# A change to a kernel

A Trainium2 kernel in Tile for eight cores. Each change is traced through the code before it is run; then its result is given, and at the end why.

## The inputs

From the reference program:

~~~python
D_MODEL = 1024
BATCH = 1
SEQ = 1024
DEPTH = 1
GLA_HEADS = 4
GLA_DK = 64
GLA_DV = 128
GLA_KEY = GLA_HEADS * GLA_DK
GLA_VAL = GLA_HEADS * GLA_DV
GLA_RANK = 16
GLA_TAU = 16.0
GLA_CHUNK = 64
SGU_HEADS = 4
SGU_CHUNK = 128
SGU_W = 512
SGU_DH = SGU_W // SGU_HEADS
CONV_GROUPS = 4
CONV_W = 512
CONV_K = 3
N_BRANCH = 3
D_FF = 2816
FFN_CONV_K = 3
EPS = 1e-6
IN_SPLITS = (GLA_KEY, GLA_KEY, GLA_VAL, GLA_VAL, GLA_RANK, SGU_W, SGU_W, CONV_W, CONV_W, CONV_W, N_BRANCH * D_MODEL)
IN_COLS = 2 * GLA_KEY + 2 * GLA_VAL + GLA_RANK + 2 * SGU_W + 3 * CONV_W + N_BRANCH * D_MODEL
kernel_name = 'hybrid_gla_sgu_shortconv_convffn'
_first_inputs = setup_float32
_narrow_inputs = setup_float32
~~~

The reference program's inputs, by name, type and shape, before any split over the cores:

~~~text
x: bfloat16 [1, 1024, 1024]
norm_mix: bfloat16 [1, 1024]
w_in: bfloat16 [1, 1024, 7184]
gla_w_alpha: bfloat16 [1, 16, 256]
gla_b_alpha: bfloat16 [1, 256]
gla_norm: bfloat16 [1, 512]
gla_w_out: bfloat16 [1, 512, 1024]
sgu_ln_g: bfloat16 [1, 512]
sgu_ln_b: bfloat16 [1, 512]
sgu_ws: bfloat16 [1, 4, 128, 128]
sgu_bs: bfloat16 [1, 4, 128]
sgu_w_out: bfloat16 [1, 512, 1024]
conv_w: bfloat16 [1, 3, 512]
conv_w_out: bfloat16 [1, 512, 1024]
w_o: bfloat16 [1, 1024, 1024]
norm_ffn: bfloat16 [1, 1024]
ffn_w_up: bfloat16 [1, 1024, 5632]
ffn_conv_w: bfloat16 [1, 3, 5632]
ffn_conv_b: bfloat16 [1, 5632]
ffn_w_down: bfloat16 [1, 2816, 1024]
norm_final: bfloat16 [1024]
~~~

## The kernel

This version passes the check below.

~~~python
import ml_dtypes
import numpy as np
import concourse.bass as bass
from concourse import mybir
from concourse.replica_groups import PhysicalAddress, get_dma_mask_from_physical, logical_to_physical_core_id
BF = mybir.dt.bfloat16
F32 = mybir.dt.float32
AF = mybir.ActivationFunctionType
ALU = mybir.AluOpType
AX = mybir.AxisListType
GROUPS = [list(range(8))]
EPS = 1e-6
DFF = 2816
XS = set("xt junk".split())
EARLY = set("""xoc wgt2 wgt1 wgt0 wvs wqk wsu wcc wcx wcb wg hT v_t gv_t a_t gjunk aT q_b k_b
k_s q_s k_e q_m kT scm mx u_b cc_b pcv t1 t2 t3 th sg vn x_b0 x_b1 x_b2""".split())
MID = set("x_g0 x_g1 x_g2 sta cs sp eb enb osq sgr".split())
LATE = set("wdn ub x_a cw cv mg sq h2 xn fj fo".split())
FC = 352
FT = (128, 128, 96)
def input_shard_spec():
    h = ("core_b", "hbm")
    return {
        "x": (None, "core_a", None),
        "gla_w_alpha": (None, None, h),
        "gla_b_alpha": (None, h),
        "gla_norm": (None, h),
        "sgu_ln_g": (None, h),
        "sgu_ln_b": (None, h),
        "sgu_ws": (None, h, None, None),
        "sgu_bs": (None, h, None),
        "conv_w": (None, None, h),
    }
def kernel(tc, ins, outs):
    nc = tc.nc
    V, S, P, T, G = nc.vector, nc.scalar, nc.gpsimd, nc.tensor, nc.sync
    x = ins["x"][0]
    w_in = ins["w_in"][0].rearrange("(k p) c -> p k c", p=128)
    out = outs[0][0]
    vpid = V.partition_id()
    vhf4 = V.snap((vpid // 4) * 4)
    vhd = V.snap(vpid % 4)
    with tc.sbuf_pool(name="sb", bufs=1) as sb, \
            tc.sbuf_pool(name="dy", bufs=1) as dy, \
            tc.psum_pool(name="pa", bufs=5) as pa, \
            tc.psum_pool(name="pb", bufs=3) as pb:
        offs = {}
        pos_x, pos_e, pos_m, pos_l = [0], [20480], [0], [0]
        def at(cnt, shape, dt, name):
            n = int(np.prod(shape[1:])) * (2 if dt == BF else 4)
            t = dy.tile(shape, dt, name=name, offset=cnt[0])
            offs[name] = cnt[0]
            cnt[0] += (n + 31) // 32 * 32
            return t
        def st(shape, dt, name):
            if name in XS:
                return at(pos_x, shape, dt, name)
            if name in EARLY:
                return at(pos_e, shape, dt, name)
            if name in MID:
                return at(pos_m, shape, dt, name)
            if name.rstrip("012345") in LATE:
                return at(pos_l, shape, dt, name)
            return sb.tile(shape, dt, name=name)
        def big(name):
            return pa.tile([128, 512], F32, name=name, tag="A")
        def sml(shape, dt, name):
            return pb.tile(shape, dt, name=name, tag="B")
        r_st = st([128, 8, 8], F32, "r_st")
        r_sm = st([128, 8, 130], BF, "r_sm")
        r_b = [st([128, 8, 64], BF, f"r_b{b}") for b in range(3)]
        r_g = [st([128, 8, 256 if b == 1 else 128], BF, f"r_g{b}") for b in range(3)]
        r_hh = [st([128, 4096], BF, f"r_hh{h}") for h in range(2)]
        r_h = [[r_hh[h][:, 2048 * q:2048 * q + 2048].rearrange("p (r f) -> p r f", r=8) for q in range(2)] for h in range(2)]
        r_a = [st([128, 8, 192], BF, f"r_a{h}") for h in range(2)]
        r_rs = [st([128, 8, 64], F32, f"r_rs{h}") for h in range(2)]
        r_o = [r_hh[0][:].rearrange("p (r f) -> p r f", r=8)]
        for g in range(2):
            r_o.append(r_hh[1][:, 2048 * g:2048 * g + 2048].rearrange("p (r f) -> p r f", r=8))
        shared = [r_st, r_sm, *r_b, *r_g, *r_hh, *r_rs, *r_a]
        scr = st([128, 4], F32, "scr")
        V.memset(scr[:], 1.0)
        ones = st([128, 128], BF, "ones")
        V.memset(ones[:], 1.0)
        eye = np.eye(128, dtype=np.float32)
        up = np.triu(np.ones((128, 128), np.float32))
        blk = up.copy()
        blk[0:64, 64:128] = 0
        cst_d = nc.inline_tensor(np.concatenate([eye, up, blk], 1).astype(ml_dtypes.bfloat16), name="cst_d")
        cst = st([128, 384], BF, "cst")
        nmx = st([128, 8], BF, "nmx")
        S.dma_start(out=cst[:], in_=cst_d[:, :])
        with nc.allow_non_contiguous_dma(reason="one column of scales"):
            S.dma_start(out=nmx[:], in_=ins["norm_mix"][0].rearrange("(k p) -> p k", p=128))
        ident, upper, cmask = cst[:, 0:128], cst[:, 128:256], cst[:, 256:384]
        S.activation(scr[:, 1:2], scr[:, 0:1], AF.Sqrt)
        wout = [st([128, 4, 1024], BF, f"wo_{b}") for b in range(3)]
        def wout_load(b, q):
            nme = ("gla_w_out", "sgu_w_out", "conv_w_out")[b]
            src = ins[nme][0].rearrange("(k p) c -> p k c", p=128)
            load(out=wout[b][:, 2 * q:2 * q + 2, :], in_=src[:, 2 * q:2 * q + 2, :])
        loads = []
        def load(**kw):
            d = G.dma_start(**kw)
            depth = 3 if len(loads) < 10 else 2
            if len(loads) >= depth:
                tc.add_manual_dep(d.ins, loads[-depth].ins.name, mybir.DependencyInfo(
                    mybir.DependencyClass.Sync, mybir.DependencyReason.DATA), reason="queue depth")
            loads.append(d)
            return d
        xt = st([128, 4, 1024], BF, "xt")
        for i in range(4):
            load(out=xt[:, i, :], in_=x[128 * i:128 * i + 128, :])
        pid = G.partition_id()
        hd = G.snap(pid % 4)
        wgt = [st([128, 8, 256], BF, f"wgt{b}") for b in range(3)]
        def wgt_load(b):
            load(out=wgt[b][:], in_=w_in[:, :, bass.ds(hd * 256 + 4112 + 1024 * b, 256)])
        def wload(name, off):
            t = st([128, 8, 128], BF, name)
            load(out=t[:], in_=w_in[:, :, bass.ds(hd * 128 + off, 128)])
            return t
        wgt_load(2)
        wvs = st([128, 8, 272], BF, "wvs")
        wqk = st([128, 8, 128], BF, "wqk")
        load(out=wvs[:, :, 0:128], in_=w_in[:, :, bass.ds(hd * 128 + 512, 128)])
        load(out=wvs[:, :, 128:256], in_=w_in[:, :, bass.ds(hd * 128 + 2064, 128)])
        load(out=wvs[:, :, 256:272], in_=w_in[:, :, 1536:1552])
        load(out=wqk[:, :, 0:64], in_=w_in[:, :, bass.ds(hd * 64, 64)])
        load(out=wqk[:, :, 64:128], in_=w_in[:, :, bass.ds(hd * 64 + 256, 64)])
        wcc = wload("wcc", 3088)
        wcx = wload("wcx", 3600)
        wcb = wload("wcb", 2576)
        wsu = wload("wsu", 1552)
        wg = wload("wg", 1024)
        xoc = st([128, 4, 256], BF, "xoc")
        load(out=xoc[:], in_=x.rearrange("(i p) c -> p i c", p=128)[:, :, bass.ds(hd * 256, 256)])
        wgt_load(1)
        wgt_load(0)
        hfm_d = nc.inline_tensor(np.repeat(np.array([0, 0, 0, 0, 1, 1, 1, 1], np.float32)[:, None], 128, 1), name="hfm_d")
        hfm = st([128, 1], F32, "hfm")
        load(out=hfm[:], in_=hfm_d[bass.ds(pid, 1), :].rearrange("a p -> p a"))
        for b in (1, 2, 0):
            for q in range(2):
                wout_load(b, q)
        wo = st([128, 8, 1024], BF, "wo")
        src = ins["w_o"][0].rearrange("(k p) c -> p k c", p=128)
        for q in range(4):
            load(out=wo[:, 2 * q:2 * q + 2, :], in_=src[:, 2 * q:2 * q + 2, :])
        gF = st([128, 512], BF, "gF")
        gQ = st([128, 256], BF, "gQ")
        pr_np = np.concatenate([np.tile(np.eye(m, dtype=np.float32), (128 // m, 128 // m)) for m in (64, 32)], 1)
        pair_d = nc.inline_tensor(pr_np, name="pair_d")
        pair = st([128, 256], F32, "pair")
        wup = st([128, 8, 704], BF, "wup")
        src = ins["ffn_w_up"][0].rearrange("(k p) c -> p k c", p=128)
        rmask = st([64, 8, 64], BF, "rmask")
        V.memset(rmask[:], 1.0)
        V.memset(rmask[:, :, 0:1], 0.0)
        ones8 = st([64, 8], F32, "ones8")
        V.memset(ones8[:], 1.0)
        mhalf = st([128, 4], F32, "mhalf")
        V.memset(mhalf[:], -0.5)
        s_e = st([128, 130], BF, "s_e")
        V.memset(s_e[64:128, 0:128], 0.0)
        with tc.collective(replica_groups=GROUPS, shared_outs=[t[:] for t in shared], sems=16) as cc, \
                tc.manual_schedule(engines={mybir.EngineType.PE, mybir.EngineType.Activation, mybir.EngineType.SP,
                                            mybir.EngineType.Pool, mybir.EngineType.DVE}):
            sems = list(cc.sems)
            def xchg(dst, src_ap, **kw):
                sem = sems.pop(0)
                inc = cc.remote_dma_broadcast_einops(dst, src_ap, remote_sem=sem, **kw)
                cc.wait_inc(sem, inc, acquire=[dst])
            kT = st([128, 4, 2, 64], BF, "kT")
            P.memset(kT[:], 0.0)
            wrm = sml([128, 512], F32, "wrm")
            for i in range(38):
                T.matmul(wrm[:, 0:128], ones[:], ones[:], start=(i == 0), stop=(i == 37))
            pm1 = st([32, 128], BF, "pm1")
            V.memset(pm1[:], 0.0)
            P.dma_start(out=pm1[8:9, :], in_=ins["gla_norm"][:, :])
            P.dma_start(out=pm1[9:10, 0:64], in_=ins["gla_b_alpha"][:, :])
            P.dma_start(out=pm1[10:13, :], in_=ins["conv_w"][0])
            wal = st([16, 64], BF, "wal")
            P.dma_start(out=wal[:], in_=ins["gla_w_alpha"][0])
            ws_t = st([128, 128], BF, "ws_t")
            P.dma_start(out=ws_t[:], in_=ins["sgu_ws"][0, 0])
            bs_t = st([1, 128], BF, "bs_t")
            P.dma_start(out=bs_t[:], in_=ins["sgu_bs"][0])
            P.dma_start(out=pm1[13:14, :], in_=ins["sgu_ln_g"][:, :])
            lnb = st([128, 128], BF, "lnb")
            P.dma_start(out=lnb[:], in_=ins["sgu_ln_b"][0].partition_broadcast(128))
            pm2 = st([32, 128], BF, "pm2")
            V.memset(pm2[:], 0.0)
            ppid = P.partition_id()
            P.dma_start(out=pm2[0:8, :], in_=ins["norm_ffn"][0].rearrange("(k p) -> k p", p=128))
            for gv in range(2):
                for j in range(3):
                    r0 = 8 + (gv * 3 + j) * 4
                    w = FT[j]
                    P.dma_start(out=pm2[r0:r0 + 3, 0:w],
                                in_=ins["ffn_conv_w"][0][:, bass.ds(ppid * FC + DFF * gv + 128 * j, w)])
                    P.dma_start(out=pm2[r0 + 3:r0 + 4, 0:w],
                                in_=ins["ffn_conv_b"][:, bass.ds(ppid * FC + DFF * gv + 128 * j, w)])
            ss = st([128, 4], F32, "ss")
            rs = st([128, 4], F32, "rs")
            junk = st([128, 1024], BF, "junk")
            hT = st([128, 8, 512], BF, "hT")
            dg = [st([128, 128], BF, f"dg{i}") for i in range(4)]
            nmf = st([128, 8], F32, "nmf")
            V.tensor_copy(nmf[:], nmx[:])
            for i in range(4):
                S.activation(junk[:], xt[:, i, :], AF.Square, accum_out=ss[:, i:i + 1])
                S.activation(rs[:, i:i + 1], ss[:, i:i + 1], AF.Sqrt, bias=EPS, scale=1.0 / 1024)
            pts = {}
            def root(i):
                V.reciprocal(rs[:, i:i + 1], rs[:, i:i + 1])
                V.tensor_scalar(dg[i][:], ident[:], rs[:, i:i + 1], None, ALU.mult)
            def xpose(i, warm):
                for q in range(2):
                    pt = pts[i, q] = big(f"pt{i}{q}")
                    for k in range(4):
                        T.matmul(pt[:, 128 * k:128 * k + 128], xt[:, i, 512 * q + 128 * k:512 * q + 128 * k + 128], dg[i][:],
                                 start=(k == 0), stop=(k == 3))
                for w in range(warm):
                    T.matmul(wrm[:, 0:128], ones[:], ones[:], start=(w == 0), stop=(w == warm - 1))
            def evac(i, q, eng):
                dst, pt = hT[:, 4 * q:4 * q + 4, 128 * i:128 * i + 128], pts[i, q]
                if eng == "V":
                    V.tensor_tensor(dst, pt[:].rearrange("p (a b) -> p a b", a=4),
                                    nmx[:, 4 * q:4 * q + 4].unsqueeze(2).to_broadcast([128, 4, 128]), ALU.mult)
                else:
                    for k in range(4):
                        S.activation(dst[:, k, :], pt[:, 128 * k:128 * k + 128], AF.Copy, scale=nmf[:, 4 * q + k:4 * q + k + 1])
            root(0)
            xpose(0, 5)
            evac(0, 0, "V")
            root(1)
            xpose(1, 5)
            evac(0, 1, "V")
            evac(1, 0, "V")
            root(2)
            xpose(2, 0)
            root(3)
            xpose(3, 0)
            evac(1, 1, "V")
            evac(2, 1, "S")
            evac(2, 0, "V")
            evac(3, 1, "S")
            evac(3, 0, "V")
            S.activation(scr[:, 2:3], scr[:, 0:1], AF.Gelu_apprx_tanh)
            def proj(name, w, lo=0, split=False, at=None):
                p = big(name)
                if split:
                    for t in range(2):
                        for k in range(8):
                            T.matmul(p[:, 256 * t:256 * t + 256], w[:, k, lo:lo + 128], hT[:, k, 256 * t:256 * t + 256],
                                     start=(t == 0 and k == 0), stop=(t == 1 and k == 7))
                    return p
                for k in range(8):
                    if at and at[0] == k:
                        at[1]()
                    T.matmul(p[:], w[:, k, lo:lo + 128], hT[:, k, :], start=(k == 0), stop=(k == 7))
                return p
            x_g = [None] * 3
            last = []
            def gates(b, mid=None):
                if b != 1:
                    x_g[b] = st([128, 8, 2, 64], BF, f"x_g{b}")
                for j in range(2):
                    p = proj(f"pg{b}{j}", wgt[b], 128 * j, split=(b == 2 and j == 0), at=mid[j] if mid else None)
                    w = S.activation(x_g[b][:, :, j, :], p[:].rearrange("p (s t) -> p s t", s=8), AF.Tanh, scale=0.5)
                last.append(w)
                xchg(r_g[b][:], x_g[b][:].rearrange("p s j t -> p s (j t)"), rearrange="R p S f -> S p R f")
            gates(2)
            pmp = sml([128, 32], BF, "pmp")
            T.transpose(pmp[:], pm1[:], ident[0:32, 0:32])
            prm = st([128, 32], F32, "prm")
            V.tensor_copy(prm[:], pmp[:])
            gnh = st([128, 1], F32, "gnh")
            V.tensor_scalar(gnh[:], prm[:, 8:9], 0.5, None, ALU.mult)
            nba = st([128, 1], F32, "nba")
            V.tensor_scalar(nba[:], prm[:, 9:10], -1.0, None, ALU.mult)
            pws = sml([128, 128], BF, "pws")
            T.transpose(pws[:], ws_t[:], ident[:])
            wsT = st([128, 128], BF, "wsT")
            V.tensor_tensor(wsT[:], pws[:], upper[:], ALU.mult)
            v_t = st([128, 4, 128], BF, "v_t")
            gv_t = st([128, 4, 128], BF, "gv_t")
            a_t = st([128, 4, 16], BF, "a_t")
            stt = st([128, 2, 4], F32, "stt")
            gjunk = st([128, 128], BF, "gjunk")
            for i in range(4):
                p = big(f"pv{i}")
                for k in range(8):
                    T.matmul(p[:, 0:272], hT[:, k, 128 * i:128 * i + 128], wvs[:, k, :], start=(k == 0), stop=(k == 7))
                V.tensor_copy(a_t[:, i, :], p[:, 256:272])
                V.tensor_copy(v_t[:, i, :], p[:, 0:128])
                S.activation(gv_t[:, i, :], p[:, 128:256], AF.Gelu_apprx_tanh, accum_out=stt[:, 0, i:i + 1])
                V.scalar_tensor_tensor(gjunk[:], gv_t[:, i, :], 1.0, gv_t[:, i, :], ALU.mult, ALU.mult,
                                       accum_out=stt[:, 1, i:i + 1])
            pr = sml([128, 128], F32, "pr")
            T.matmul(pr[:], lnb[:], wsT[:], start=True, stop=False)
            T.matmul(pr[:], ones[0:1, :], bs_t[:], start=False, stop=True)
            rmx = st([128, 128], F32, "rmx")
            V.tensor_copy(rmx[:], pr[:])
            xchg(r_st[:], stt[:].rearrange("p a b -> p (a b)"), repeat="R p f -> S p R f")
            pa_t = sml([16, 512], BF, "pa_t")
            for i in range(4):
                T.transpose(pa_t[:, 128 * i:128 * i + 128], a_t[:, i, :], ident[:])
            aT = st([16, 512], BF, "aT")
            V.tensor_copy(aT[:], pa_t[:])
            pqk = proj("pqk", wqk)
            pz = sml([64, 512], F32, "pz")
            T.matmul(pz[:], wal[:], aT[:], start=True, stop=True)
            sp = st([64, 512], F32, "sp")
            S.activation(sp[:], pz[:], AF.Softplus, bias=nba[0:64, :], scale=-1.0)
            q_b = st([64, 512], BF, "q_b")
            k_b = st([64, 512], BF, "k_b")
            V.tensor_copy(k_b[:], pqk[64:128, :])
            S.activation(q_b[:], pqk[0:64, :], AF.Copy, scale=0.125)
            S.activation(scr[:, 3:4], scr[:, 0:1], AF.Exp)
            cs = st([64, 8, 64], F32, "cs")
            V.tensor_tensor_scan(cs[:].rearrange("p a b -> p (a b)"), rmask[:].rearrange("p a b -> p (a b)"),
                                 sp[:], 0.0, ALU.mult, ALU.add)
            pcu = st([64, 9], F32, "pcu")
            V.memset(pcu[:, 0:1], 0.0)
            V.tensor_tensor_scan(pcu[:, 1:9], ones8[:], cs[:, :, 63], 0.0, ALU.mult, ALU.add)
            eb = st([64, 512], BF, "eb")
            enb = st([64, 512], BF, "enb")
            csf = cs[:].rearrange("p a b -> p (a b)")
            S.activation(enb[:], csf, AF.Exp, scale=1.0 / 16)
            dec = st([64, 8], F32, "dec")
            S.activation(dec[:], cs[:, :, 63], AF.Exp, scale=-1.0 / 16)
            S.activation(eb[:], csf, AF.Exp, scale=-1.0 / 16)
            pex = st([64, 8], F32, "pex")
            S.activation(pex[:], pcu[:, 0:8], AF.Exp, scale=-1.0 / 16)
            k_s = st([64, 8, 64], BF, "k_s")
            q_s = st([64, 8, 64], BF, "q_s")
            k_e = st([64, 8, 64], BF, "k_e")
            q_m = st([64, 8, 64], BF, "q_m")
            fl = lambda t: t[:].rearrange("p a b -> p (a b)")
            V.tensor_tensor(fl(k_s), k_b[:], enb[:], ALU.mult)
            V.tensor_tensor(k_e[:], k_s[:], dec[:].unsqueeze(2).to_broadcast([64, 8, 64]), ALU.mult)
            dez = st([64, 8], F32, "dez")
            V.memset(dez[:, 0:1], 0.0)
            V.tensor_copy(dez[:, 1:8], dec[:, 1:8])
            V.tensor_tensor(fl(q_s), q_b[:], eb[:], ALU.mult)
            dez_v = dy.tile([64, 64, 8], F32, name="dez_v", offset=offs["wvs"])
            P.tensor_copy(dez_v[:], dez[:].unsqueeze(1).to_broadcast([64, 64, 8]))
            pcc = proj("pcc", wcc)
            cc_b = st([128, 512], BF, "cc_b")
            S.activation(cc_b[:], pcc[:], AF.Copy)
            pcx = proj("pcx", wcx)
            pke = sml([128, 4, 64], BF, "pke")
            for i in range(4):
                T.transpose(pke[:, i, :], k_e[:, 2 * i:2 * i + 2, :].rearrange("p a b -> p (a b)"), ident[0:64, 0:64])
            for p in range(2):
                V.tensor_copy(kT[64 * p:64 * p + 64, :, p, :], pke[64 * p:64 * p + 64, :, :])
            psc = big("psc")
            for i in range(4):
                T.matmul(psc[:, 128 * i:128 * i + 128], k_s[:, 2 * i:2 * i + 2, :].rearrange("p a b -> p (a b)"),
                         q_s[:, 2 * i:2 * i + 2, :].rearrange("p a b -> p (a b)"), start=(i == 0), stop=(i == 3))
            pxo = sml([128, 2, 512], BF, "pxo")
            for j in range(2):
                for i in range(4):
                    T.transpose(pxo[:, j, 128 * i:128 * i + 128], xoc[:, i, 128 * j:128 * j + 128], ident[:])
            pcv = st([128, 514], BF, "pcv")
            V.memset(pcv[:, 0:2], 0.0)
            V.tensor_tensor(pcv[:, 2:514], pcx[:], cc_b[:], ALU.mult)
            lst = st([128, 8], F32, "lst")
            V.tensor_reduce(lst[:], r_st[:, bass.ds(vhf4, 4), :].rearrange("p r c -> p c r"), AX.X, ALU.add)
            lvr = st([128, 4], F32, "lvr")
            V.tensor_scalar(lst[:], lst[:], 1.0 / 512, None, ALU.mult)
            V.tensor_tensor(lvr[:], lst[:, 0:4], lst[:, 0:4], ALU.mult)
            V.tensor_tensor(lvr[:], lst[:, 4:8], lvr[:], ALU.subtract)
            V.tensor_scalar(lvr[:], lvr[:], 0.0, EPS, ALU.max, ALU.add)
            P.tensor_tensor(lvr[:], lvr[:], mhalf[:], ALU.pow)
            P.tensor_tensor(q_m[:], q_s[:], pex[:].unsqueeze(2).to_broadcast([64, 8, 64]), ALU.mult)
            t1 = st([128, 512], BF, "t1")
            t2 = st([128, 512], BF, "t2")
            t3 = st([128, 512], BF, "t3")
            S.activation(t1[:], pcv[:, 2:514], AF.Copy, scale=prm[:, 12:13])
            x_g[1] = st([128, 8, 4, 64], BF, "x_g1")
            for j in range(2):
                S.activation(x_g[1][:, :, 2 + j, :], pxo[:, j, :].rearrange("p (s t) -> p s t", s=8), AF.Copy)
            pst = [sml([64, 64, 8], F32, f"pst{g}") for g in range(2)]
            sta = st([64, 128, 8], F32, "sta")
            lnm = st([128, 4], F32, "lnm")
            for g in range(2):
                for n in range(8):
                    T.matmul(pst[g][:, :, n], kT[:, n // 2, n % 2, :], v_t[:, n // 2, 64 * g:64 * g + 64],
                             start=(n == 0), stop=(n == 7))
                V.tensor_tensor_scan(sta[:, 64 * g:64 * g + 64, :].rearrange("p v n -> p (v n)"),
                                     dez_v[:].rearrange("p v n -> p (v n)"),
                                     pst[g][:].rearrange("p v n -> p (v n)"), 0.0, ALU.mult, ALU.add)
            V.tensor_copy(s_e[0:64, 0:128], sta[:, :, 7])
            V.tensor_copy(s_e[:, 128:130], pcv[:, 512:514])
            V.scalar_tensor_tensor(lnm[:], lst[:, 0:4], -1.0, lvr[:], ALU.mult, ALU.mult)
            xchg(r_sm[:], s_e[:], repeat="R p f -> S p R f")
            s_b = st([64, 7, 128], BF, "s_b")
            S.activation(s_b[:], sta[:, :, 0:7].rearrange("p v n -> p n v"), AF.Copy)
            vn = st([128, 4, 128], BF, "vn")
            for i in range(4):
                S.activation(vn[:, i, :], gv_t[:, i, :], AF.Identity, bias=lnm[:, i:i + 1], scale=lvr[:, i:i + 1])
            pcb = proj("pcb", wcb)
            scm = st([128, 4, 128], BF, "scm")
            V.scalar_tensor_tensor(scm[:], psc[:].rearrange("p (a b) -> p a b", a=4), 3.0e38,
                                   cmask[:].unsqueeze(1).to_broadcast([128, 4, 128]), ALU.min, ALU.mult)
            V.scalar_tensor_tensor(t2[:], pcv[:, 1:513], prm[:, 11:12], t1[:], ALU.mult, ALU.add)
            V.scalar_tensor_tensor(t3[:], pcv[:, 0:512], prm[:, 10:11], t2[:], ALU.mult, ALU.add)
            x_b = [st([128, 512], BF, f"x_b{b}") for b in range(3)]
            V.tensor_tensor(x_b[2][:], pcb[:], t3[:], ALU.mult)
            cbh = st([128, 2], F32, "cbh")
            V.tensor_copy(cbh[:], pcb[:, 0:2])
            def a2a(*bs):
                sem, inc = sems.pop(0), 0
                for b in bs:
                    inc += cc.remote_dma_broadcast_einops(r_b[b][:], x_b[b][:].rearrange("p (s t) -> p s t", s=8),
                                                          remote_sem=sem, rearrange="R p S t -> S p R t")
                cc.wait_inc(sem, inc, acquire=[r_b[b][:] for b in bs])
            psu = proj("psu", wsu)
            u_b = st([128, 512], BF, "u_b")
            S.activation(u_b[:], psu[:], AF.Gelu_apprx_tanh)
            pgo = proj("pgo", wg)
            th = st([128, 512], BF, "th")
            S.activation(th[:], pgo[:], AF.Tanh, scale=0.5)
            po = big("po")
            for i in range(4):
                T.matmul(po[:, 128 * i:128 * i + 128], v_t[:, i, :], scm[:, i, :], start=(i == 0), stop=False)
            for n in range(1, 8):
                T.matmul(po[:, 64 * n:64 * n + 64], s_b[:, n - 1, :], q_s[:, n, :], start=False, stop=False)
            smb = st([64, 128], BF, "smb")
            V.tensor_scalar(smb[:].unsqueeze(1), r_sm[0:64, bass.ds(vhd, 1), 0:128], hfm[0:64, 0:1], None, ALU.mult)
            osq = st([128, 512], BF, "osq")
            hv = st([128, 2], F32, "hv")
            V.tensor_scalar(hv[:].unsqueeze(1), r_sm[:, bass.ds(vhd, 1), 128:130], hfm[:, 0:1], None, ALU.mult)
            fx = st([128, 2], F32, "fx")
            V.tensor_scalar(fx[:], hv[:], prm[:, 10:11], None, ALU.mult)
            V.scalar_tensor_tensor(fx[:, 0:1], hv[:, 1:2], prm[:, 11:12], fx[:, 0:1], ALU.mult, ALU.add)
            V.tensor_tensor(fx[:], fx[:], cbh[:], ALU.mult)
            V.tensor_tensor(x_b[2][:, 0:2], x_b[2][:, 0:2], fx[:], ALU.add)
            def carry():
                T.matmul(po[:], smb[:], fl(q_m), start=False, stop=True)
                S.activation(osq[:], po[:], AF.Square)
            carry()
            pmx = big("pmx")
            for i in range(4):
                T.matmul(pmx[:, 128 * i:128 * i + 128], vn[:, i, :], wsT[:], start=(i == 0), stop=(i == 3))
            def pos_mm():
                pos = sml([128, 4], F32, "pos")
                for i in range(4):
                    T.matmul(pos[:, i:i + 1], osq[:, 128 * i:128 * i + 128], ones[:, 0:1], start=(i == 0), stop=(i == 3))
                ov = st([128, 4], F32, "ov")
                V.tensor_scalar(ov[:], pos[:], 1.0 / 128, EPS, ALU.mult, ALU.add)
                P.tensor_tensor(ov[:], ov[:], mhalf[:], ALU.pow)
                V.scalar_tensor_tensor(sg[:], th[:], 1.0, pgo[:], ALU.add, ALU.mult)
                V.scalar_tensor_tensor(sgr[:], po[:], gnh[:, 0:1], sg[:], ALU.mult, ALU.mult)
                for i in range(4):
                    V.tensor_scalar(odg[:, i, :], ident[:], ov[:, i:i + 1], None, ALU.mult)
            mx = st([128, 4, 128], BF, "mx")
            V.scalar_tensor_tensor(mx[:], pmx[:].rearrange("p (a b) -> p a b", a=4), prm[:, 13:14],
                                   rmx[:].unsqueeze(1).to_broadcast([128, 4, 128]), ALU.mult, ALU.add)
            V.tensor_tensor(x_b[1][:], mx[:].rearrange("p a b -> p (a b)"), u_b[:], ALU.mult)
            a2a(2, 1)
            sg = st([128, 512], BF, "sg")
            odg = st([128, 4, 128], BF, "odg")
            sgr = st([128, 512], BF, "sgr")
            def mid():
                por = sml([128, 512], F32, "por")
                for i in range(4):
                    T.matmul(por[:, 128 * i:128 * i + 128], ones[:], odg[:, i, :], start=(i == 0), stop=(i == 3))
                V.tensor_tensor(x_b[0][:], por[:], sgr[:], ALU.mult)
                a2a(0)
            gates(1, ((3, pos_mm), (4, mid)))
            gates(0)
            S.activation(scr[:, 1:2], scr[:, 0:1], AF.Sqrt)
            pmp2 = sml([128, 32], BF, "pmp2")
            T.transpose(pmp2[:], pm2[:], ident[0:32, 0:32])
            prf = st([128, 32], F32, "prf")
            V.tensor_copy(prf[:], pmp2[:])
            nfb = st([128, 8], BF, "nfb")
            V.tensor_copy(nfb[:], pmp2[:, 0:8])
            py = {}
            mg = {}
            x2, h2w = [], []
            def ymm(h, b):
                p = big(f"py{h}{b}")
                for m in range(8):
                    for d in range(4):
                        T.matmul(p[:, 64 * m:64 * m + 64], wout[b][:, d, 128 * m:128 * m + 128],
                                 r_b[b][:, 4 * h + d, :], start=(m == 0 and d == 0), stop=(m == 7 and d == 3))
                py[h, b] = p
            def gmul(h, b):
                t = st([128, 512], BF, f"mg{h}{b}")
                V.scalar_tensor_tensor(t[:].rearrange("p (r f) -> p r f", r=4), r_g[b][:, 4 * h:4 * h + 4, 0:128], 1.0,
                                       py[h, b][:].rearrange("p (r f) -> p r f", r=4),
                                       ALU.add, ALU.mult)
                mg[h, b] = t
            def madd(h, a, b):
                V.tensor_tensor(mg[h, b][:], mg[h, a][:], mg[h, b][:], ALU.add)
            xn, sq = [], []
            def womm(h, at=None):
                pc = sml([128, 512], F32, f"pc{h}")
                for m in range(8):
                    if m == 4 and at:
                        at()
                    for k in range(8):
                        T.matmul(pc[:, 64 * m:64 * m + 64], wo[:, k, 128 * m:128 * m + 128],
                                 mg[h, 0][:, 64 * k:64 * k + 64], start=(m == 0 and k == 0), stop=(m == 7 and k == 7))
                x2.append(st([128, 8, 64], BF, f"x2{h}"))
                sq.append(st([128, 8, 64], BF, f"sq{h}"))
                xn.append(st([128, 8, 64], BF, f"xn{h}"))
                return pc
            def resid(h, q, pc):
                xx = x2[h][:, 4 * q:4 * q + 4]
                V.scalar_tensor_tensor(xx.rearrange("p (d j) t -> p d j t", j=2),
                                       pc[:, 256 * q:256 * q + 256].rearrange("p (d j t) -> p d j t", d=2, j=2), 0.5,
                                       r_g[1][:, 4 * h + 2 * q:4 * h + 2 * q + 2, 128:256].rearrange("p d (j t) -> p d j t", j=2),
                                       ALU.mult, ALU.add)
                V.tensor_tensor(xn[h][:, 4 * q:4 * q + 4], xx, nfb[:, 4 * q:4 * q + 4].unsqueeze(2).to_broadcast([128, 4, 64]),
                                ALU.mult)
                if h == 0:
                    xchg(r_h[0][q], xn[0][:, 4 * q:4 * q + 4].rearrange("p a b -> p (a b)"), repeat="R p f -> S p R f")
                S.activation(sq[h][:, 4 * q:4 * q + 4], xx, AF.Square)
            def normx(h):
                pn = sml([128, 64], F32, f"pn{h}")
                for k in range(8):
                    T.matmul(pn[:], ones[:], sq[h][:, k, :], start=(k == 0), stop=(k == 7))
                sd = st([128, 64], F32, f"sd{h}")
                S.activation(sd[:], pn[:], AF.Sqrt, bias=EPS, scale=1.0 / 1024)
                h2w.append(V.reciprocal(sd[:], sd[:]))
                if h == 0:
                    xchg(r_rs[h][:], sd[:], repeat="R p f -> S p R f")
                else:
                    sem = sems.pop(0)
                    dst = r_hh[1][:].rearrange("p (r f) -> p r f", r=8)
                    inc = cc.remote_dma_broadcast_einops(dst, xn[1][:].rearrange("p a b -> p (a b)"), remote_sem=sem,
                                                         repeat="R p f -> S p R f")
                    inc += cc.remote_dma_broadcast_einops(r_rs[h][:], sd[:], remote_sem=sem, repeat="R p f -> S p R f")
                    cc.wait_inc(sem, inc, acquire=[dst, r_rs[h][:]])
            src = ins["ffn_w_up"][0].rearrange("(k p) c -> p k c", p=128)
            for gv in range(2):
                d = load(out=wup[:, :, FC * gv:FC * gv + FC], in_=src[:, :, bass.ds(pid * FC + DFF * gv, FC)])
                tc.add_manual_dep(d.ins, last[2].ins.name, mybir.DependencyInfo(
                    mybir.DependencyClass.Sync, mybir.DependencyReason.DATA), reason="behind the exchange")
            load(out=pair[:], in_=pair_d[:, :])
            for q in range(4):
                load(out=gQ[32 * q:32 * q + 32, :], in_=ins["norm_final"][256 * q:256 * q + 256].partition_broadcast(32))
            for q in range(2):
                load(out=gF[64 * q:64 * q + 64, :], in_=ins["norm_final"][512 * q:512 * q + 512].partition_broadcast(64))
            ymm(0, 1)
            gmul(0, 1)
            ymm(0, 2)
            gmul(0, 2)
            madd(0, 1, 2)
            ymm(0, 0)
            gmul(0, 0)
            madd(0, 2, 0)
            ymm(1, 1)
            gmul(1, 1)
            ymm(1, 2)
            gmul(1, 2)
            madd(1, 1, 2)
            pc0 = womm(0)
            ymm(1, 0)
            resid(0, 0, pc0)
            gmul(1, 0)
            madd(1, 2, 0)
            resid(0, 1, pc0)
            pc1 = womm(1, lambda: normx(0))
            for q in range(2):
                resid(1, q, pc1)
            wdn = []
            def second():
                normx(1)
                S.activation(scr[:, 2:3], scr[:, 0:1], AF.Silu)
                wdn.extend([st([128, 8, 1024], BF, f"wdn{j}") for j in range(3)])
                src = ins["ffn_w_down"][0].rearrange("(r q) n -> q r n", q=FC)
                for q in range(4):
                    for j in range(3):
                        d = load(out=wdn[j][0:FT[j], 2 * q:2 * q + 2, :],
                                    in_=src[128 * j:128 * j + FT[j], 2 * q:2 * q + 2, :])
                        tc.add_manual_dep(d.ins, h2w[1].ins.name, mybir.DependencyInfo(
                            mybir.DependencyClass.Sync, mybir.DependencyReason.DATA), reason="behind the exchange")
            ub = [st([128, 2 + 1024], BF, f"ub{t}") for t in range(6)]
            for t in range(6):
                V.memset(ub[t][:, 0:2], 0.0)
            x_a = [st([128, 3, 512], BF, f"x_a{h}") for h in range(2)]
            V.memset(x_a[0][96:128, 2, :], 0.0)
            V.memset(x_a[1][96:128, 2, :], 0.0)
            cv = [st([128, 512], BF, f"cv{t}") for t in range(2)]
            cw = [st([128, 512], BF, f"cw{t}") for t in range(6)]
            rk = [[r_h[0][k // 4].rearrange("p r (k t) -> p k r t", k=4)[:, k % 4] for k in range(8)],
                  [r_hh[1][:].rearrange("p (r k t) -> p k r t", r=8, k=8)[:, k] for k in range(8)]]
            def up(h, j, gv):
                n, t = FT[j], gv * 3 + j
                r0 = 8 + t * 4
                p = big(f"pu{h}{t}")
                for k in range(8):
                    T.matmul(p[0:n, :].rearrange("p (r t) -> p r t", r=8), wup[:, k, FC * gv + 128 * j:FC * gv + 128 * j + n],
                             rk[h][k], start=(k == 0), stop=(k == 7))
                if h == 0 and t == 0:
                    second()
                u = ub[t][0:n, 512 * h:512 * h + 514]
                V.tensor_tensor(u[:, 2:514], p[0:n, :], r_rs[h][0:n].rearrange("p r t -> p (r t)"), ALU.mult)
                S.activation(cw[t][0:n, :], u[:, 2:514], AF.Identity, bias=prf[0:n, r0 + 3:r0 + 4],
                             scale=prf[0:n, r0 + 2:r0 + 3])
                S.activation(cv[gv][0:n, :], u[:, 1:513], AF.Copy, scale=prf[0:n, r0 + 1:r0 + 2])
            def glu(h, j, gv):
                n, t = FT[j], gv * 3 + j
                r0 = 8 + t * 4
                c = cw[t][0:n, :]
                V.scalar_tensor_tensor(c, ub[t][0:n, 512 * h:512 * h + 512], prf[0:n, r0:r0 + 1], c, ALU.mult, ALU.add)
                V.tensor_tensor(c, c, cv[gv][0:n, :], ALU.add)
                if gv == 0:
                    S.activation(c, c, AF.Silu)
                    return
                V.tensor_tensor(x_a[h][0:n, j, :], cw[j][0:n, :], c, ALU.mult)
                if j == 2:
                    if h:
                        S.activation(scr[:, 1:2], scr[:, 0:1], AF.Sqrt)
                    xchg(r_a[h][:].rearrange("p r (j t) -> p r j t", j=3),
                         x_a[h][:].rearrange("p j (s t) -> p j s t", s=8), rearrange="R p j S t -> S p R j t")
            steps = [(h, j, gv) for h in range(2) for j in range(3) for gv in range(2)]
            for i, step in enumerate(steps):
                up(*step)
                if i:
                    glu(*steps[i - 1])
            glu(*steps[-1])
            pes = []
            def down(i, r0, r1):
                h, t0, m = ((0, 0, 64), (1, 0, 32), (1, 32, 32))[i]
                c, w = 128 // m, 8 * m
                if r0 == 0:
                    pe = big(f"pe{i}")
                    pes.append(pe)
                    for k in range(w // 128):
                        for q in range(c):
                            T.matmul(pe[m * q:m * q + m, 128 * k:128 * k + 128], x2[h][:, w // 128 * q + k, t0:t0 + m], ident[:],
                                     start=(k == 0), stop=False)
                pe = pes[i]
                for r in range(r0, r1):
                    for j in range(3):
                        n = FT[j]
                        for q in range(c):
                            T.matmul(pe[m * q:m * q + m, 0:w], r_a[h][0:n, r, 64 * j + t0:64 * j + t0 + m],
                                     wdn[j][0:n, r, w * q:w * q + w], start=False, stop=(r == 7 and j == 2))
            def gather(i, fo):
                sem = sems.pop(0)
                for arm in tc.SwitchCoreId([mybir.EngineType.Pool], n=256):
                    node, rank = arm.node_id_4, arm.logical % 8
                    phys = [logical_to_physical_core_id(arm.logical - rank + r, node, trn_type="TRN2") for r in range(8)]
                    to = PhysicalAddress.from_phys(phys[0])
                    if rank:
                        cc.remote_dma(r_o[i][:, rank, :], fo, remote_sem=sem, pid=to.pnc, routing_id=to.rid,
                                      dma_engine_mask=get_dma_mask_from_physical(phys[rank], phys[0]))
                    else:
                        inc = sum(get_dma_mask_from_physical(p, phys[0]).bit_count() for p in phys[1:])
                        cc.wait_inc(sem, inc, acquire=[r_o[i][:, 1:8, :]])
            fin = []
            def final(i):
                h, t0, m = ((0, 0, 64), (1, 0, 32), (1, 32, 32))[i]
                w = 8 * m
                pe = pes[i]
                fs = st([128, 1], F32, f"fs{i}")
                fo = st([128, w], BF, f"fo{i}")
                S.activation(fo[:], pe[:, 0:w], AF.Square, accum_out=fs[:])
                pf = sml([128, 1], F32, f"pf{i}")
                T.matmul(pf[:], pair[:, 0:128] if m == 64 else pair[:, 128:256], fs[:], start=True, stop=True)
                fr = st([128, 1], F32, f"fr{i}")
                S.activation(fr[:], pf[:], AF.Sqrt, bias=EPS, scale=1.0 / 1024)
                V.reciprocal(fr[:], fr[:])
                fin.append(V.scalar_tensor_tensor(fo[:], pe[:, 0:w], fr[:, 0:1], (gF if m == 64 else gQ)[:], ALU.mult, ALU.mult))
                gather(i, fo[:])
                return fo
            def store(i, fo, eng):
                h, t0, m = ((0, 0, 64), (1, 0, 32), (1, 32, 32))[i]
                w = 8 * m
                rows = out[512 * h:512 * h + 512, :].rearrange("(r t) f -> t r f", t=64)[t0:t0 + m]
                ds = []
                for q in range(128 // m):
                    ds.append(eng[q % len(eng)].dma_start(out=rows[:, 0, w * q:w * q + w], in_=fo[m * q:m * q + m, :]))
                for q in range(128 // m):
                    ds.append(eng[q % len(eng)].dma_start(out=rows[:, 1:8, w * q:w * q + w], in_=r_o[i][m * q:m * q + m, 1:8, :]))
                return ds
            down(0, 0, 8)
            down(1, 0, 2)
            f0 = final(0)
            store(0, f0, [G])
            down(1, 2, 8)
            down(2, 0, 2)
            f1 = final(1)
            down(2, 2, 8)
            f2 = final(2)
            for d in store(1, f1, [G, S]):
                tc.add_manual_dep(d.ins, fin[2].ins.name, mybir.DependencyInfo(
                    mybir.DependencyClass.Sync, mybir.DependencyReason.DATA), reason="behind the last gather")
            store(2, f2, [G, S])
~~~

## The check

Each version is built for the chip and then run in the instruction-level simulator with its race detector on. The run must end, and the outputs must be finite and agree with the reference within bounds. A version can fail by a data race, a semaphore race, a deadlock, NaN or inf, wrong values, a read of memory that it has not written, or a refusal by the build. The simulator fills memory that was never written with NaN and refuses most reads of bytes that still belong to an earlier tile. Tile gives a tile its slot at its first write; tiles of one tag take their slots in the order in which the code first writes them, while other ready work may be reordered; a deadlock over slots is found when the kernel is built.

## Change 1, to the kernel above

~~~diff
--- before.py
+++ after.py
@@ -74,10 +74,8 @@
         r_h = [[r_hh[h][:, 2048 * q:2048 * q + 2048].rearrange("p (r f) -> p r f", r=8) for q in range(2)] for h in range(2)]
         r_a = [st([128, 8, 192], BF, f"r_a{h}") for h in range(2)]
         r_rs = [st([128, 8, 64], F32, f"r_rs{h}") for h in range(2)]
-        r_o = [r_hh[0][:].rearrange("p (r f) -> p r f", r=8)]
-        for g in range(2):
-            r_o.append(r_hh[1][:, 2048 * g:2048 * g + 2048].rearrange("p (r f) -> p r f", r=8))
-        shared = [r_st, r_sm, *r_b, *r_g, *r_hh, *r_rs, *r_a]
+        o_d = nc.dram_tensor("o_d", [2, 8, 64, 1024], BF)
+        shared = [r_st, r_sm, *r_b, *r_g, *r_hh, *r_rs, *r_a, o_d]
         scr = st([128, 4], F32, "scr")
         V.memset(scr[:], 1.0)
         ones = st([128, 128], BF, "ones")
@@ -583,6 +581,8 @@
                                     in_=src[128 * j:128 * j + FT[j], 2 * q:2 * q + 2, :])
                         tc.add_manual_dep(d.ins, h2w[1].ins.name, mybir.DependencyInfo(
                             mybir.DependencyClass.Sync, mybir.DependencyReason.DATA), reason="behind the exchange")
+                    if q < 2:
+                        load(out=o_d[q, :].rearrange("r t f -> (r t) f"), in_=x[:, :])
             ub = [st([128, 2 + 1024], BF, f"ub{t}") for t in range(6)]
             for t in range(6):
                 V.memset(ub[t][:, 0:2], 0.0)
@@ -647,17 +647,18 @@
                             T.matmul(pe[m * q:m * q + m, 0:w], r_a[h][0:n, r, 64 * j + t0:64 * j + t0 + m],
                                      wdn[j][0:n, r, w * q:w * q + w], start=False, stop=(r == 7 and j == 2))
             def gather(i, fo):
+                h, t0, m = ((0, 0, 64), (1, 0, 32), (1, 32, 32))[i]
                 sem = sems.pop(0)
                 for arm in tc.SwitchCoreId([mybir.EngineType.Pool], n=256):
                     node, rank = arm.node_id_4, arm.logical % 8
                     phys = [logical_to_physical_core_id(arm.logical - rank + r, node, trn_type="TRN2") for r in range(8)]
                     to = PhysicalAddress.from_phys(phys[0])
                     if rank:
-                        cc.remote_dma(r_o[i][:, rank, :], fo, remote_sem=sem, pid=to.pnc, routing_id=to.rid,
+                        cc.remote_dma(o_d[h, rank, t0:t0 + m].rearrange("t (c f) -> c t f", f=8 * m), fo, remote_sem=sem, pid=to.pnc, routing_id=to.rid,
                                       dma_engine_mask=get_dma_mask_from_physical(phys[rank], phys[0]))
                     else:
                         inc = sum(get_dma_mask_from_physical(p, phys[0]).bit_count() for p in phys[1:])
-                        cc.wait_inc(sem, inc, acquire=[r_o[i][:, 1:8, :]])
+                        cc.wait_inc(sem, inc, acquire=[o_d[h, 1:8, t0:t0 + m]])
             fin = []
             def final(i):
                 h, t0, m = ((0, 0, 64), (1, 0, 32), (1, 32, 32))[i]
@@ -677,23 +678,19 @@
             def store(i, fo, eng):
                 h, t0, m = ((0, 0, 64), (1, 0, 32), (1, 32, 32))[i]
                 w = 8 * m
-                rows = out[512 * h:512 * h + 512, :].rearrange("(r t) f -> t r f", t=64)[t0:t0 + m]
-                ds = []
-                for q in range(128 // m):
-                    ds.append(eng[q % len(eng)].dma_start(out=rows[:, 0, w * q:w * q + w], in_=fo[m * q:m * q + m, :]))
-                for q in range(128 // m):
-                    ds.append(eng[q % len(eng)].dma_start(out=rows[:, 1:8, w * q:w * q + w], in_=r_o[i][m * q:m * q + m, 1:8, :]))
-                return ds
+                rows = out[512 * h:512 * h + 512, :].rearrange("(r t) f -> r t f", t=64)[:, t0:t0 + m]
+                return [eng.dma_start(out=rows[0].rearrange("t (c f) -> c t f", f=w), in_=fo[:]),
+                        eng.dma_start(out=rows[1:8].rearrange("r t f -> r (t f)"), in_=o_d[h, 1:8, t0:t0 + m].rearrange("r t f -> r (t f)"))]
             down(0, 0, 8)
             down(1, 0, 2)
             f0 = final(0)
-            store(0, f0, [G])
+            store(0, f0, G)
             down(1, 2, 8)
             down(2, 0, 2)
             f1 = final(1)
             down(2, 2, 8)
             f2 = final(2)
-            for d in store(1, f1, [G, S]):
+            for d in store(1, f1, S):
                 tc.add_manual_dep(d.ins, fin[2].ins.name, mybir.DependencyInfo(
                     mybir.DependencyClass.Sync, mybir.DependencyReason.DATA), reason="behind the last gather")
-            store(2, f2, [G, S])
+            store(2, f2, G)
~~~

### Trace

1. The hunks, in order.
 - Views: `r_o`, three views over `r_hh[0]` and `r_hh[1]`, goes. `o_d = nc.dram_tensor("o_d", [2, 8, 64, 1024], BF)` joins `shared`.
 - `second()`: for `q` of 0 and 1, a `load` copies `x[:, :]` into `o_d[q]` on SP.
 - `gather`: the destination becomes `o_d[h, rank, t0:t0 + m]` viewed as (c, t, f). The acquire becomes `o_d[h, 1:8, t0:t0 + m]`. `sem` and `inc` keep their form.
 - `store`: one DMA from `fo` to row block 0, and one from `o_d` to row blocks 1 to 7.
 - Calls: single engines G, S, G replace the lists.

2. Names and shapes. `shared_outs=[t[:] for t in shared]` slices the DRAM handle as it slices the tiles. `x` has 512 rows, since `xt` reads `x[128 * i:128 * i + 128, :]` for i of 0 to 3. `o_d[q, :]` is [8, 64, 1024], and `"r t f -> (r t) f"` makes it [512, 1024]. Both sides are BF, because `xt` is BF and is loaded from `x` on the same hardware queue, where a cast is not allowed. The copy is legal in size and type.

3. Index mapping in `gather`. For i=0: h=0, t0=0, m=64, f=512, c=2. `fo` is [128, 512], with partition 64*q+t holding features 512*q and up, as `pe[m * q:m * q + m, ...]` builds it. The destination in (c, t, f) order visits q, then t, then f, the same element order. For i=1: m=32, f=256, c=4, rows 0 to 31 of block 1. For i=2: rows 32 to 63. The three regions are disjoint and cover both halves, so the values land correctly.

4. Is a [128, 512] source against a [2, 64, 512] destination accepted? Element counts agree: 65,536 and 65,536. The SBUF side keeps its partitions in dim 0, which is what the DMA rules in the Trainium skill require. The multi-dimensional view is on the DRAM side. Whether the builder wants equal ranks is not decided by the printed lines, so this stays a small risk.

5. Semaphore count. Each of ranks 1 to 7 sends once with `dma_engine_mask=get_dma_mask_from_physical(phys[rank], phys[0])`, and rank 0 adds the bit counts of those masks. The destination now has an outermost dim of 2 or 4 instead of 128 partitions, and the Trainium skill's DMA page picks the engine count from such dims. How `remote_dma` shares a mask out is not printed, and the accounting line is unchanged, so no mismatch follows from the code.

6. Store reads. On core 0 the read of `o_d[h, 1:8, t0:t0 + m]` overlaps the acquired region of `cc.wait_inc(sem, inc, acquire=[...])`, so it follows arrival. On cores 1 to 7 nothing remote arrives in `o_d`. Would the read there find NaN? The new `load` of `x` fills all 512 rows of both halves on every core, and the store's local read-after-write dependence waits for it. The unwritten-read question closes with that line. `rows[1:8].rearrange("r t f -> r (t f)")` merges whole 1024-wide rows, so its strides are sound.

7. The same `load` runs on core 0, where `o_d[h, 1:8]` is also the target of seven remote writes in each gather. Is core 0's fill ordered before those writes? Locally, `wait_inc` can be held behind the fill by its acquire, but that instruction waits only on core 0. It does not delay a sender. An order would need a chain from completion of the fill on core 0, through something core 0 sends, to a sender's gather.

8. Following that chain backwards. Rank 3's `gather(0, ...)` sits on its Pool queue after the two `r_a` exchanges, and its `fo` needs `down(0, 0, 8)`, which reads `r_a[0]`. So rank 3 depends on core 0's sends of `x_a[0]` and, through queue order and waits, `x_a[1]`. On core 0, `x_a[h]` comes from `glu`, which reads `cw` and `cv`. Those come from `ub`, and `ub` from `wup`, `r_h`/`r_hh[1]` and `r_rs`. None of these reads `wdn` or `o_d`.

9. Are SP loads awaited along the way? The loads in `second()` go: q=0 with three `wdn` pieces, then fill 0; q=1 with three pieces, then fill 1; then six more pieces. `load` orders each DMA after the one two places earlier. That chain runs between SP DMAs only. The first engine to need these loads is PE in `down`, which reads `wdn[j]` after every `up` step, hence after what both `x_a` sends need. Core 0's `down` feeds core 0's own `fo` and sends nothing to the other ranks.

10. Could core 0's `down(0, 0, 8)` still force order? It waits for `wdn` pieces up to r=7, whose loads are chained beyond fill 1. By the depth chain, core 0's own `pe0` may follow some fills. Other ranks run `down` against their own `wdn`, with their own fills. A slow SP on core 0 and a quick rank 3 is therefore allowed: rank 3 writes `o_d[0, 3, 0:64]` while core 0's fill 0 is pending or in flight.

11. Do the earlier buffers show the same gap? Under the old code, `r_o[0]` aliased `r_hh[0]`, whose last core-0 accesses were reads by `up(0, ...)`. Those precede core 0's `x_a[0]` send, which every sender's `fo` consumes. `r_o[1]` and `r_o[2]` follow likewise from `x_a[1]`. That ordering came from data flow. The new fill is a local write outside it. The collective is opened with `shared_outs` before the fill is issued, so anything exchanged at opening cannot cover it, and no line printed after the fill tells peers it is complete.

12. Would bytes suffer? If the fill lands after a remote write, core 0 stores input rows of `x` in place of results. The DMA page states that nothing orders DMAs across engines except a completion semaphore. Before wrong values are certain, there are two unordered writes to one DRAM range.

13. Remaining places. `store(1, f1, S)` still returns a list, so the loop adding dependences on `fin[2]` works. Stores for i=0 and i=2 on G write disjoint rows of `out`. Removing `r_o` frees no wait needed elsewhere, since `r_hh` has no later writer. Remote writes into HBM are a known kind in the Trainium skill's hang page, and no crossbar transpose runs here.

14. Weighing. Values, shapes and local ordering hold. The deciding fault is on core 0: the SP fill of `o_d` and the remote writes of ranks 1 to 7 hit the same bytes with no happens-before edge. A build refusal over a local write into a shared buffer, or over the rank difference of step 4, is possible but unsupported by a printed line. Overwritten results are the weaker form of the same fault. The forecast is a data race on `o_d`.

Verdict before the run: it fails with a data race (chance of passing: 24 in 100).

### Result

The version failed with a data race.

~~~text
concourse.bass_interp.WorkerRaceCondition: Worker process crashed during simulation: 1 (exit code 1)
Worker 1 raised bass_rust.RaceCondition: Multi-core race on o_d: prior op issued by core 0, current op issued by core 1 (detected on core 0)
WRITE(o_d) without proper synchronization with prior op WRITE(o_d) that updates DMAHW3_88 to 96, but this WRITE only waited on DMAHW3_88 >= 64. The prior op is SDMA packets on HWDGE queue of SP (qSPDynamicHW) engines 0,1,2,3,4,5,6,7,8,9,10,11,12,13,14,15 (#41 on engine 0).
Prior Instruction I-1208 :  SP DMACopy wait:S[DMAHW1_88]>=96 out=[dt.bfloat16@o_d_set:[[32768, 16], [1, 32768]]] in=[dt.bfloat16@x_set:[[32768, 16], [1, 32768]]] queue=qSPDynamicHW mode=Copy oob_is_err=True cce_op=AluOpType.bypass single_packet=False ant_dge_precooked=False  update:S[DMAHW3_88]+=16 layer=timed_kernel
Current Instruction I-1500 :  PL RemoteDMAHostgenTriggerAnt wait:S[monotonic_255]>=R[Pool_monotonic_255_cnt] out=[dt.bfloat16@o_d_set+65536:[[512, 2], [1024, 64], [1, 512]]] in=[dt.bfloat16@fo0_1486_set:[[512, 128], [1, 512]]] local_sem_update=SyncUpdate(sync_type='semaphore', id=117, ant_name='DMAHOSTGEN0_88', update_mode='sem-add-imm', update_value=16, update_reg=None) dma_engine_masks=[65535] alu_ops=[0] n_srcs=[1] n_dsts=[1] dst_core_ids=[4] dst_routing_ids=[0] dst_write_sems=[114] dst_write_sem_names=['collective_13_88'] src_core_ids=[256] src_read_sems=[256] src_read_sem_names=['']  laye [cut]
Prior Instruction Traceback:
File "kernel.py", line 627, in kernel
up(*step)
File "kernel.py", line 604, in up
second()
File "kernel.py", line 585, in second
load(out=o_d[q, :].rearrange("r t f -> (r t) f"), in_=x[:, :])
File "kernel.py", line 102, in load
d = G.dma_start(**kw)
~~~

## Trying a fix

Step 10 found this: I-1208 is core 0's SP fill of `o_d[0]`, raising `DMAHW3_88` to 96; core 1's gather write I-1500 had only 64 behind it. The repair must put each fill's completion before core 0's `x_a[h]` send, which every sender's `fo` consumes.

~~~diff
--- before.py
+++ after.py
@@ -570,5 +570,5 @@
             for q in range(2):
                 resid(1, q, pc1)
-            wdn = []
+            wdn, fills = [], []
             def second():
                 normx(1)
@@ -583,5 +583,5 @@
                             mybir.DependencyClass.Sync, mybir.DependencyReason.DATA), reason="behind the exchange")
                     if q < 2:
-                        load(out=o_d[q, :].rearrange("r t f -> (r t) f"), in_=x[:, :])
+                        fills.append(load(out=o_d[q, :].rearrange("r t f -> (r t) f"), in_=x[:, :]))
             ub = [st([128, 2 + 1024], BF, f"ub{t}") for t in range(6)]
             for t in range(6):
@@ -617,6 +617,8 @@
                     S.activation(c, c, AF.Silu)
                     return
-                V.tensor_tensor(x_a[h][0:n, j, :], cw[j][0:n, :], c, ALU.mult)
+                xa = V.tensor_tensor(x_a[h][0:n, j, :], cw[j][0:n, :], c, ALU.mult)
                 if j == 2:
+                    tc.add_manual_dep(xa.ins, fills[h].ins.name, mybir.DependencyInfo(
+                        mybir.DependencyClass.Sync, mybir.DependencyReason.DATA), reason="fill before the gather")
                     if h:
                         S.activation(scr[:, 1:2], scr[:, 0:1], AF.Sqrt)
~~~

The last Vector write of `x_a[h]` now waits for fill h, so the exchange, the peers' `down` and their gathers all follow it. Fill 0 serves `gather(0)`, fill 1 the other two. The fills need nothing from `x_a`, so no cycle appears. What remains is whether the Vector instruction takes a wait on a DMA, and whether the reads of `o_d` hide a second fault. Chance of passing: 80 in 100.

The patched version passed the check.

The pass confirms that a Vector instruction takes the wait on an SP DMA, that no cycle arises, and that the reads of `o_d` hide no second fault for this check; the patched version was not run on a chip. The patch cures the fault. The "must" before the run is stricter than the rule for fill 0: on every sender the `pf` matmul of `final(0)` stands behind `down(1, 0, 2)` on PE, which reads `r_a[1]`, so core 0's `x_a[1]` send could carry fill 0 as well. The patch gives up the overlap of each fill with the last product into `x_a[h]`, also on ranks 1 to 7, whose `o_d` no peer writes.

## Why change 1 failed

The rule, from the code: a peer's write must follow core 0's completed fill through something core 0 sends. The `load` chain links only SP loads, and `cc.wait_inc` executes nothing by default and holds no peer's send. Before the change, the readers of `r_hh` fed the `x_a` sends, and that protected `r_o`.

On a chip nothing printed shows the fill landing late, although no line guarantees that order.

The trace in hindsight. The forecast was right. Steps 8 to 11 decided it. One statement is false. Step 7 says of `wait_inc` that "that instruction waits only on core 0"; by default it executes nothing, and core 0's later accesses to the acquired buffer wait. The conclusion survives.

Step 4's doubt about ranks is settled: the message prints the 2 × 64 × 512 destination with the 128 × 512 source, built and simulated. Step 14's possible build refusal is settled with it. Step 5 rested on how `remote_dma` uses its mask, which is not printed; the patched version passes with that line unchanged.

To carry over. When a local fill is added to a buffer that peers write remotely, trace from the fill's completion, through something this core sends, to each peer's write; a local dependence or `acquire` on the receiver does not order the senders.
